# A change to a kernel

A Trainium2 kernel in Tile. Each change is traced through the code before it is run; then its result is given, and at the end why.

## The inputs

From the reference program:

~~~python
D_MODEL = 1024
BATCH = 1
SEQ = 2048
DEPTH = 1
D_INNER = D_MODEL
HEAD_DIM = 64
N_HEADS = D_INNER // HEAD_DIM
N_MIXERS = 2
GRID_W = 64
NA_ROWS = 8
NA_COLS = 16
NA_QBLOCK = 16
NA_KBLOCK = NA_QBLOCK + NA_COLS
DIL_PAIRS = ((128, 1), (512, 4), (2048, 16))
N_DIL_GROUPS = len(DIL_PAIRS)
RMS_EPS = 1e-6
NEG_INF = -1e30
kernel_name = "hybrid_natten_dilated_encoder"
_drawn_inputs = setup_inputs
def setup_inputs(seed: int = 0) -> dict:
    key = jax.random.key(seed)
    ks = jax.random.split(key, 10)
    f32 = jnp.float32
    n_in_a = 4 * D_INNER
    n_in_b = (3 * N_DIL_GROUPS + 1) * D_INNER
    return {
        "x": jax.random.normal(ks[0], (BATCH, SEQ, D_MODEL), f32),
        "norm_0": 1.0 + 0.02 * jax.random.normal(ks[1], (D_MODEL,), f32),
        "w_in_0": jax.random.normal(ks[2], (D_MODEL, n_in_a), f32) * D_MODEL ** -0.5,
        "rpb_0": 0.02 * jax.random.normal(ks[3], (N_HEADS, 2 * NA_ROWS - 1, 2 * NA_COLS - 1), f32),
        "w_out_0": jax.random.normal(ks[4], (D_INNER, D_MODEL), f32) * D_INNER ** -0.5,
        "norm_1": 1.0 + 0.02 * jax.random.normal(ks[5], (D_MODEL,), f32),
        "w_in_1": jax.random.normal(ks[6], (D_MODEL, n_in_b), f32) * D_MODEL ** -0.5,
        "w_out_1": jax.random.normal(ks[7], (D_INNER, D_MODEL), f32) * D_INNER ** -0.5,
        "norm_f": 1.0 + 0.02 * jax.random.normal(ks[8], (D_MODEL,), f32),
    }
def setup_inputs(seed=0):
    import zlib
    import numpy as np
    out = dict(_drawn_inputs(seed))
    spreads = {}
    factors = {'norm_0': 8.0, 'rpb_0': 24.106, 'norm_f': 8.985}
    for name, (base, spread) in spreads.items():
        noise = np.random.default_rng([zlib.crc32(name.encode()), seed]).standard_normal(out[name].shape)
        drawn = base * np.exp(spread * noise) if base else spread * noise
        out[name] = __import__('jax').numpy.asarray(drawn.astype(out[name].dtype))
    for name, factor in factors.items():
        out[name] = (out[name] * factor).astype(out[name].dtype)
    return out
~~~

## The kernel

This version passes the check below. Parts that the changes do not touch are left out, as marked.

~~~python
from contextlib import ExitStack
from types import SimpleNamespace
import numpy as np
import concourse.bass as bass
import concourse.tile as tile
from concourse import mybir
from concourse._compat import with_exitstack
from concourse.masks import make_identity
F32 = mybir.dt.float32
F32R = mybir.dt.float32r
BF16 = mybir.dt.bfloat16
I32 = mybir.dt.int32
# ... lines 13 to 16 left out
S, D, H, HD = 2048, 1024, 16, 64
ROWS, GW, KH, KW = 32, 64, 8, 16
NK = D // 128
NU = 4 * D // 256
NP = H // 2
EPS = 1e-6
ROOT = (0.703952253, 2.38924456)
ROOT_K = 2 * (2 * ROOT[0]) ** 2
NF_SCALE = -2 * ROOT[0] * 0.375 * ROOT_K ** 2
# ... lines 26 to 33 stand in the diff
TABLE_AT = {"mid": 0, "top": 1012, "end": 1748}
KINDS = {"q": 0, "k": 4, "v": 8, "g": 12}
def bias_tables(rpb):
    out = []
    for q0, k0, n in TABLES.values():
# ... lines 39 to 45 stand in the diff
                ok = (kr >= rs) & (kr < rs + KH) & (kc >= cs) & (kc < cs + KW)
                b = rpb[:, np.clip(kr - qr + KH - 1, 0, 2 * KH - 2), np.clip(kc - qc + KW - 1, 0, 2 * KW - 2)]
                got.append(np.where(ok, b, np.float32(NEG)).reshape(NP, 2, 32, -1))
            out.append(np.concatenate(got, axis=2).transpose(0, 2, 1, 3).reshape(NP, 128, -1))
    return np.concatenate(out, axis=2)
@with_exitstack
def build(ctx, tc, x, xr, xt, wg, bias, w_out, n0, nf, out):
    nc = tc.nc
    ctx.enter_context(tc.manual_schedule())
    dram = ctx.enter_context(tc.tile_pool(name="dram", bufs=1, space=DRAM))
    qd = [dram.tile([128, S], F32, name=f"qd{p}") for p in range(NP)]
    kd = [dram.tile([128, S], F32, name=f"kd{p}") for p in range(NP)]
    sgd = [dram.tile([128, S], F32, name=f"sgd{p}") for p in range(NP)]
    vd = [dram.tile([4, S, 128], F32, name=f"vd{u}") for u in range(2)]
    ogd = [dram.tile([128, 4, NP, 128], F32, name=f"ogd{T}") for T in range(4)]
# ... lines 61 to 64 left out
    def pool(name, bufs):
        p = ctx.enter_context(tc.tile_pool(name=name, bufs=bufs))
        return lambda shape, dt, nm: p.tile(shape, dt, name=nm, tag=name)
    one = ctx.enter_context(tc.tile_pool(name="one", bufs=1))
# ... lines 69 to 75 stand in the diff
    def vh(shape, dt, nm):
        if not vhalf:
# ... lines 78 to 83 stand in the diff
    pt = pool("pt", 1)
    mp = pool("mp", 10)
    ep = pool("ep", 2)
# ... lines 87 to 91 left out
    rbp = pool("rbp", 3)
    tiny = ctx.enter_context(tc.tile_pool(name="tiny", bufs=6))
# ... lines 94 to 99 left out
    for _ in range(8):
# ... lines 101 to 109 left out
    g0 = one.tile([128, NK], F32, name="g0")
    accs = [one.tile([128, 512], F32, name=f"acc{i}") for i in range(2)]
    nc.scalar.dma_start(g0, n0)
# ... lines 113 to 122 left out
    woh, wol = {}, {}
    quarters = {"B11": (0, 0), "B12": (0, 1), "B21": (1, 0), "B22": (1, 1)}
    def load_item(it):
        kind, a, b = it
# ... lines 127 to 135 left out
        kind, a, b = it
# ... lines 137 to 161 left out
    rows = {}
    def square(t, half, tile_):
        c = t // 4
        if c not in rows:
            rows[c] = tiny.tile([128, 8], F32, name="ss")
# ... lines 167 to 209 left out
    units_two = [(k, j) for j in range(3) for k in "kqg"]
# ... lines 211 to 217 left out
    end = len(halves)
# ... lines 219 to 234 left out
        kind, a, b = it
# ... lines 236 to 252 left out
        for _ in range(n):
# ... lines 254 to 264 left out
        while it in items[state["used"]:]:
# ... lines 266 to 273 left out
    def store(key, lag, f):
        n = len(later)
        while n and later[n - 1][0] > clock[0] + lag:
            n -= 1
        later.insert(n, (clock[0] + lag, key, f))
# ... lines 279 to 283 left out
    def must(*keys):
        assert all(k in written for k in keys), keys
        for n in range(len(later) - 1, -1, -1):
            if later[n][1] in keys:
                for _ in range(n + 1):
                    later.pop(0)[2]()
                break
# ... lines 291 to 294 left out
    def give(kind, hp, c, t, bank_=False):
        while sum(e[1][0] in "kqg" for e in later) > 1:
# ... lines 297 to 299 left out
        to, at = (lambda o: lay(kind, o), of(kind, t)) if bank_ else (lambda o: o, t)
# ... lines 301 to 340 left out
    def seven_products(us, c0, X1, also):
# ... lines 342 to 344 left out
        made, held = [0], []
# ... lines 346 to 373 left out
        def keep(n, home=None):
            kind = us[n][0]
            U[n, 1] = home or ep([128, 512], F32, "p1")
            nc.scalar.activation(lay(kind, U[n, 1]), of(kind, B[n, 1]), AF.Copy)
# ... lines 378 to 393 left out
        def scale_held():
# ... lines 395 to 397 left out
            held = None
# ... lines 399 to 488 left out
    def load_s(q, *js):
        for j in js:
            if q in vsp:
# ... lines 492 to 494 left out
                for i, t in enumerate(W[q, b]):
# ... lines 496 to 499 left out
    def split_s(q, *js):
        for j in js:
# ... lines 502 to 505 left out
            split_to(h, l, VR.pop((q, j)).rearrange("p (k c) -> p k c", c=256), None)
    def part_of_values(p, X, P, i):
        o = slice(i * 128, i * 128 + 128)
        for k in range(4):
            x, w = X[uses[P][1]][k], [a[:, k % 2] for a in W[w_of[P][k // 2]]]
            for m, (a, b) in enumerate(((x[0], w[0]), (x[0], w[1]), (x[1], w[0]))):
# ... lines 512 to 514 left out
    def stage_one():
        us = [("k", j) for j in range(4)] + [(k, j) for j in range(4) for k in "qg"]
        X1 = {f: [(xs([128, 512], F32R, "h"), xs([128, 512], F32R, "l")) for _ in range(4)]
              for f in ("B11", "B21", "B22")}
# ... lines 519 to 525 stand in the diff
                 "T4": [(mp, 512)] * 2 + [(qp, 512)] * 2 + [(vh, 512)] * 4}
        def load(f, *ks):
            for k in ks:
                load_x(0, f, k, land[f][k])
        def split(f, t, ks, scale=None):
            for k in ks:
                if f[0] == "T":
                    X1.setdefault(f, []).append(tuple(place_of(a) for a in slots[f][2 * k:2 * k + 2]))
                split_to(*X1[f][k], land[t][k], gain(scale, k) if isinstance(scale, str) else scale)
# ... lines 535 to 540 left out
        def square_rows(c, hs):
            for h in hs:
                t, j = 4 * c + h // 2, h % 2
                square(t, j, rows_in.pop((t, j)))
# ... lines 545 to 551 stand in the diff
                o = 512 * (b + h)
                nc.sync.dma_start(VS[f], wg[KINDS["v"] + 2 * u + a, :, o:o + 512])
        def value_sum(j, f):
# ... lines 555 to 558 left out
            if f in vsd:
                store(("vs", f, j), 3, lambda: nc.sync.dma_start(vsd[f][j], s))
        def value_split(j, f):
            h, l = ev([128, 512], F32R, "vsh"), ev([128, 512], F32R, "vsl")
            split_to(h, l, VS[f], None)
            for i, s in enumerate((h, l)):
                store(("vs", f, j, i), 5, lambda i=i, s=s: nc.sync.dma_start(vsp[f][j, i], s.bitcast(F32)))
        def ask_rows(m):
            more_rows[m] = xp([128, 512], F32, "row"), xp([128, 512], F32, "row")
            for j in range(2):
                nc.sync.dma_start(more_rows[m][j], xr[(8 + m) * 128:(9 + m) * 128, 512 * j:512 * j + 512])
        def square_more(m):
            for j, t in enumerate(more_rows.pop(m)):
# ... lines 572 to 577 left out
        seven = seven_products(us, 0, X1, None)[2]
        made = [0]
        def forms(to):
            while made[0] <= min(to, len(seq) - 1):
                seven.form(*seq[made[0]])
                made[0] += 1
        todo = {}
        def on(i, f, *a):
            todo.setdefault(i, []).append((f, a))
        then = []
        def step(i):
            n, P = seq[i]
            seven.product(n, P)
            now, then[:] = then[:], []
# ... lines 592 to 598 stand in the diff
                f(*a)
        def first_values(k, ts=(0, 1, 2, 3)):
            x = X1["B%d1" % (k // 4 + 1)][k % 4]
            h, l = W[0, k // 2][0][:, k % 2], W[0, k // 2][1][:, k % 2]
            for m, (a, b) in enumerate(((x[0], h), (x[0], l), (x[1], h))):
# ... lines 604 to 609 left out
        def sums(*ks):
            for k in ks:
                a, b, c = land["x11"][k], land["x12"][k], land["x22"][k]
                nc.scalar.activation(b, b, AF.Copy, scale=gain("x12", k))
# ... lines 614 to 616 left out
        def sums4(*ks):
            for k in ks:
                d = land["x21"][k]
                nc.vector.scalar_tensor_tensor(d, d, gain("x21", k), land["x11"][k], op0=OP.mult, op1=OP.subtract)
        def first_out(n):
            kind, j = us[n]
            evac(kind, 2 * j, 0, seven.B[n, 2], then)
        parts_ = slice(0, 256), slice(256, 512)
        load_v0(0, 0, 0, cols=parts_[0], by=nc.scalar)
        load_x(0, "x11", 0, land["x11"][0], parts_[0])
        nc.scalar.activation(tiny.tile([128, 8], F32, name="t")[:, :1], ones[:, :1], AF.Sqrt)
        load_v0(0, 1, 0, cols=parts_[0])
        load_x(0, "x11", 0, land["x11"][0], parts_[1])
# ... lines 630 to 636 left out
        for n in range(2):
            seven.load(n, "A11", qp)
# ... lines 639 to 748 left out
        on(16, seven.sum, 1, "S4")
# ... lines 750 to 752 left out
        on(23, seven.scale_held)
        def ask_pair(a):
            spot = mkp([128, 3, 512], F32, "raw")
            for i, f in enumerate(("A21", "A22", "A11")):
                seven.load(a, f, lambda *_: spot[:, i])
        for a in (2, 4):
# ... lines 759 to 761 left out
            for f in ("A21", "A22", "A11"):
                on(d[1], seven.load, b, f)
            for i, n in ((2, a), (3, b)):
                on(d[i], seven.load, n, "A12")
            for i, n, f in ((4, a, "S1"), (4, a, "S2"), (5, b, "S1"), (5, b, "S2"), (6, a, "S3"), (7, b, "S3"), (8, a, "S4"), (9, b, "S4")):
                on(d[i], seven.sum, n, f)
        for n in range(E, len(us)):
            b = C + 7 * (n - E)
            d = (-9, -6 if n == E else -7, -7, -6, -5, -3)
            for f in ("A21", "A22", "A11"):
                on(b + d[0], seven.load, n, f)
            on(b + d[1], seven.load, n, "A12")
            for i, f in zip(d[2:], ("S1", "S2", "S3", "S4")):
                on(b + i, seven.sum, n, f)
# ... lines 776 to 788 left out
            for d, f in ((7, "S3"), (8, "S2")):
                on(C + 9 * j + d, value_split, j, f)
# ... lines 791 to 797 stand in the diff
                spot2 = mkp([128, 3, 512], F32, "spot")
                L2[f] = [spot2[:, k] for k in range(3)] + [lp([128, 512], F32, "land")]
            else:
                L2[f] = [(xp if f == "x21" else vh)([128, 512], F32, "land") for _ in range(4)]
# ... lines 802 to 806 left out
        def split2(f, x, *ks):
            for k in ks:
                X2.setdefault(f, []).append((xs([128, 512], F32R, "h"), xs([128, 512], F32R, "l")))
# ... lines 810 to 823 left out
        def give_v(u, t, p, add):
# ... lines 825 to 829 left out
            store(("v", u, t), 8, lambda: nc.sync.dma_start(dst, v.rearrange("p (h d) -> p h d", h=4)))
        def late_value(P, i):
# ... lines 832 to 837 left out
            if P in (6, 7):
                U = U2 if P == 6 else U3
                U[i] = (ev if P == 6 else xp)([128, 512], F32, "u%d" % P)
                nc.vector.tensor_tensor(U[i], p, U1[i], OP.add)
            else:
                give_v(int(P != 3), i if P == 4 else 4 + i, p, {5: U3, 4: U1, 3: U2}[P][i])
        plan = {
# ... lines 845 to 860 left out
            (3, 0): [(split_v, 0, 0, 0), (split_v, 0, 1, 0), (load_next, "x12"), (load_v0, 0, 0, 2), (load_v0, 0, 1, 2)],
# ... lines 862 to 865 left out
        for P in (6, 7, 5, 4, 3):
# ... lines 867 to 873 left out
    def stage_two():
        x12, x11, x21 = L2["x12"], L2["x11"], L2["x21"]
        x22 = [xp([128, 512], F32, "land") for _ in range(4)]
# ... lines 877 to 879 left out
        slots = {"T2": [(mp, 512)] * 8,
                 "T3": [(sp, 512)] * 2 + sixth[:5] + [(qp, 512)],
                 "T4": [(vh, 512)] * 4 + [(mp, 512)] * 2 + [sixth[5], (lp, 512)]}
        OW = {}
        def out_rows(k):
            def g():
                if k % 2:
                    spot = mkp([128, 3, 512], F32, "ow")
# ... lines 888 to 894 stand in the diff
            return g
        def out_sum(k, f):
# ... lines 897 to 901 left out
        def out_split(k, f):
            def g():
# ... lines 904 to 906 left out
                for i, s in enumerate((h, l)):
                    store(("ow", f, k, i), 5, lambda i=i, s=s: nc.sync.dma_start(wod[f][:, k, i], s.bitcast(F32)))
            return g
        def o(k, *fs):
            return [(out_sum if f[0] == "+" else out_split)(k, "T" + f[-1]) for f in fs]
        sums_at = {}
        for k in range(4):
            n = 2 * k - 8
            for i, f in enumerate([out_rows(k), None, *o(k, "+1", "=1", "+3", "=3", "+2", "=2", "+4", "=4")]):
                if f:
                    sums_at[n + i // 7, i % 7] = f
        def also(n, i):
            if (n, i) in sums_at:
                sums_at[n, i]()
            if n == 0:
# ... lines 922 to 936 stand in the diff
            nc.vector.scalar_tensor_tensor(to, ps, 0.5, u, op0=OP.mult, op1=OP.add)
        def give_v(u, t, ps, add):
            v = ev([128, 512], F32, "v")
            half(v, ps, add)
            dst = vd[u].rearrange("h n d -> n h d")[t * 128:t * 128 + 128]
# ... lines 942 to 947 stand in the diff
                    B[Q, i] = B[P, i]
# ... lines 949 to 955 stand in the diff
            elif P == 6:
                U2[i] = ev([128, 512], F32, "u2")
                half(U2[i], ps, U1[i])
            elif P == 7:
                U3[i] = xp([128, 512], F32, "u3")
                half(U3[i], ps, U1[i])
            elif P == 5:
                give_v(1, 12 + i, ps, U3[i])
            elif P == 4:
                give_v(1, 8 + i, ps, U1[i])
# ... lines 966 to 971 left out
        def sum3(*ks):
            for k in ks:
                T3[k] = xs([128, 512], F32, "t3")
                nc.vector.tensor_tensor(T3[k], x22[k], x12[k], OP.subtract)
# ... lines 976 to 979 left out
        def sum1(*ks):
            for k in ks:
                nc.vector.tensor_tensor(x12[k], x12[k], x11[k], OP.subtract)
# ... lines 983 to 985 left out
        def form(f, x, *ks):
            for k in ks:
# ... lines 988 to 991 left out
                X2.setdefault(f, []).append((h, l))
                split_to(h, l, x[k], None)
        all4 = (0, 1, 2, 3)
        plan = {
            (1, 0): [(split_v, 0, 0, 2), (split_v, 0, 1, 2)],
            (1, 1): [(split_v, 0, 0, 3), (split_v, 0, 1, 3), (norm, "x12", x12, *all4)],
# ... lines 998 to 1007 left out
            (7, 0): [(form, "T1", x12, 0, 1)],
            (7, 1): [(split_s, "S1", 0, 1)],
            (7, 2): [(split_s, "S1", 2, 3), (form, "T1", x12, 2, 3)],
# ... lines 1011 to 1024 left out
        for P in (1, 2, 6, 7, 5, 4, 3):
# ... lines 1026 to 1036 left out
    def projections():
        for n, (kind, j, ph, c) in enumerate(halves):
            state["half"] = n
            w = (KINDS[kind] + j, ph)
            for a in range(2):
                if n == len(halves) - 5 and a == 0:
                    for k in range(RES_EARLY):
# ... lines 1044 to 1053 stand in the diff
                give(kind, 2 * j + a, c, p, True)
# ... lines 1055 to 1075 stand in the diff
        def queries():
            QT[p, T] = qp([128, 512], F32, "q")
# ... lines 1078 to 1134 stand in the diff
            for s in range(2):
                places[half, s] = both[s][:, 256 * half:256 * half + WIDE * n]
            for h in range(4):
# ... lines 1138 to 1154 stand in the diff
            for s in range(2):
                o = 2 * half + s
                nc.scalar.activation(xs_[s], xs_[s], AF.Exp, bias=st[:, o:o + 1], scale=-1.0,
                                     accum_out=st[:, 4 + o:5 + o])
    def normalise(i, both=False, between=None):
        st = ST.pop(i)
        nc.vector.reciprocal(st[:, 8:12], st[:, 4:8])
        _, T, quad = pairs[i]
# ... lines 1163 to 1169 stand in the diff
                    nc.scalar.activation(t, t, AF.Copy, scale=st[:, o:o + 1])
                else:
                    nc.gpsimd.tensor_scalar(t, t, st[:, o:o + 1], 1.0, op0=OP.mult, op1=OP.mult)
        if between:
# ... lines 1174 to 1180 stand in the diff
            ph = [bank(512, f"ph{h}") for h in range(2)]
            at = (2 - b) * k
            for quad in range(2):
                for half in range(2):
                    for s in range(2):
                        for h in range(2):
                            q = slice(64 * h, 64 * h + 64)
                            o = s * 256 + half * 128 + quad * 64
                            nc.tensor.transpose(ph[h][:k, o:o + 64], X[quad, half, s][q, at:at + k], ident[q, q])
            for h in range(2):
                o, i_ = t[:k, b, :, h::2], ph[h][:k].rearrange("p (s n c) -> p s n c", s=2, c=64)
                if h:
# ... lines 1193 to 1203 stand in the diff
        for strip in range(8):
            for g0, g1 in [(0, 2), (2, 3)] if strip == 1 else [(max(strip - 1, 0), min(strip + 2, 8))]:
# ... lines 1206 to 1211 left out
                                     moving, start=strip == 0, stop=strip == 7, skip_group_check=True)
        del VT[p, T]
        og = ev([128, 512], F32, "og")
        nc.vector.tensor_tensor(og, o, SG.pop((p, T)), OP.mult)
        def keep():
            nc.sync.dma_start(ogd[T][:, :, slot(T, p)], og.rearrange("p (i q) -> p i q", i=4))
            written.add(("og", p, T))
            stored_at[p, T] = clock[0]
        store(("og", p, T), 4, keep)
    late = {}
    def late_loads():
        for j in range(2):
            nc.sync.dma_start(accs[j], bass.AP(tensor=nf.tensor, offset=nf.offset + 512 * j,
                                               ap=[[0, 128], [1, 512]]))
            store(("nf", j), 36, lambda j=j: nc.scalar.activation(accs[j], accs[j], AF.Copy, scale=float(D) ** 0.5 * NF_SCALE))
        late["nf"] = accs
    RES, G, Y = {}, {}, {}
    tiles = S // 128
    def og_ready(n):
        T = n // 4
        return all(("og", p, T) in written and clock[0] - stored_at[p, T] >= 12 for p in range(NP))
    def load_og(n):
        T, i = divmod(n, 4)
        must(*[("og", p, T) for p in range(NP)])
        G[n] = t = wp([128, NK, 128], F32, "ograw")
        nc.sync.dma_start(t, ogd[T][:, i])
    def load_res(n, j):
        RES[n, j] = rbp([128, 512], F32, "xr")
        nc.sync.dma_start(RES[n, j], x[n * 128:n * 128 + 128, 512 * j:512 * j + 512])
    def split_og(n):
        t = G[n]
        state["event"] = clock[0]
        h, l = wp([128, NK, 128], F32R, "gh"), wp([128, NK, 128], F32R, "gl")
        for j in range(2):
            s = slice(4 * j, 4 * j + 4)
            nc.scalar.activation(h[:, s], t[:, s], AF.Copy)
            nc.vector.tensor_tensor(l[:, s], t[:, s], h[:, s].bitcast(F32), OP.subtract)
        G[n] = [(h[:, i], l[:, i]) for i in range(NK)]
    squared = [0]
    def add_rows(n, j, ps):
        xr = RES.pop((n, j))
# ... lines 1253 to 1257 left out
        if n == tiles - 1:
# ... lines 1259 to 1261 left out
            for k, s in enumerate(cut):
# ... lines 1263 to 1324 left out
    def run_roots(most=99):
        while roots and most and (roots[0][0] <= clock[0] or ended[0]):
            most -= 1
            _, n, root, scale, send = roots.pop(0)
            root()
            rooted.append((n, scale, send))
    def run_scales():
        while rooted:
            n, scale, send = rooted.pop(0)
            scale()
            store(("y", n), 18, send)
    turns_ = [(0, 0), (1, 0), (2, 0), (0, 1), (1, 1), (2, 1), (3, 0), (3, 1)]
    place = {}
    for k, (n, j) in enumerate(turns_):
        place.setdefault(n, k)
    ready = dict(loaded=2, split=1, res=RES_EARLY)
    def rows_due():
        n = ready["split"]
        return (n < ready["loaded"] and "turn" in ready and place[n] <= ready["turn"] + 3 and now() - late["loaded_at"][n] >= 40 \
                and sum(1 if hasattr(g, "rearrange") else 2 for g in G.values()) <= 6)
    def split_rows():
        n = ready["split"]
        if rows_due():
            split_og(n)
            ready["split"] += 1
            return True
    def outputs():
# ... lines 1352 to 1355 left out
        def ahead(k, i=0):
            n = ready["loaded"]
            if n < PLAIN and place[n] <= k + 4 and og_ready(n):
                load_og(n)
# ... lines 1360 to 1365 left out
            if ended[0] and n < ready["loaded"] and place[n] <= k + 2 and now() - loaded_at[n] >= 28:
                split_og(n)
                ready["split"] += 1
        for k, (n, j) in enumerate(turns_):
            while n >= ready["loaded"]:
                ahead(k)
                if n >= ready["loaded"]:
                    yield None
            while n >= ready["split"]:
                split_og(ready["split"])
                ready["split"] += 1
            p = bank(512, "po")
            who = {slot(n // 4, q): q for q in range(NP)}
            for i in range(NK):
                gh, gl = G[n][i]
                q = who[i]
                while (q, j) not in woh:
                    consume(1, True)
                if k < 6 and i % 2 == 0:
                    consume(1)
                nc.tensor.matmul(p, gh, woh[q, j], start=(i == 0), stop=False)
                yield 1
                nc.tensor.matmul(p, gl, woh[q, j], start=False, stop=False)
                yield 1
                nc.tensor.matmul(p, gh, wol[q, j], start=False, stop=(i == NK - 1))
                yield 1
                ahead(k, i)
            while k >= ready["res"]:
                more_rows()
            add_rows(n, j, p)
# ... lines 1396 to 1398 left out
    PAIRS = [(n, n + 1) for n in range(PLAIN, tiles - 2, 2)] + [(tiles - 1, tiles - 2)]
# ... lines 1400 to 1403 left out
    def land(where, homes):
        for (f, k, i), h in zip(where, homes):
            TF.setdefault(f, [[None, None] for _ in range(4)])[k][i] = h
            nc.sync.dma_start(h.bitcast(F32), wod[f][:, k, i])
# ... lines 1408 to 1417 stand in the diff
        for f in ("A21", "A22"):
            load_rows_of(1, f, vh)
        for m in range(LEADERS):
            load_rest_of(m)
        land([("T2", k, i) for k in range(4) for i in range(2)], [a[k, 1] for k in range(4) for a in (woh, wol)])
        for f in ("A21", "A22"):
            load_rows_of(2, f, qp)
    def land_T4():
        land(parts7[17:], sixths() + [sp([128, 512], F32R, "t")])
    def load_rows_of(m, f, home=None):
        n, half = PAIRS[m][int(f[1]) - 1], int(f[2]) - 1
        T, i = divmod(n, 4)
        must(*[("og", p, T) for p in range(NP) if slot(T, p) // 4 == half])
        A[m, f] = (home or raw)([128, 512], F32, "raw")
        nc.sync.dma_start(A[m, f].rearrange("p (k q) -> p k q", k=4), ogd[T][:, i, 4 * half:4 * half + 4])
    def form_rows(m, P):
        src = A[m, uses[P][0]]
        F[m, P] = t = wp([128, 2, 512], F32R, "f")
        nc.scalar.activation(t[:, 0], src, AF.Copy)
        nc.vector.tensor_tensor(t[:, 1], src, t[:, 0].bitcast(F32), OP.subtract)
    def sum_rows(m, f):
        a, b, o = {"S1": ("A21", "A22", OP.add), "S2": ("S1", "A11", OP.subtract),
                   "S3": ("A11", "A21", OP.subtract), "S4": ("A12", "S2", OP.subtract)}[f]
        A[m, f] = xp([128, 512], F32, "s") if f in ("S1", "S2") else A[m, {"S3": "A21", "S4": "S2"}[f]]
        nc.vector.tensor_tensor(A[m, f], A[m, a], A[m, b], o)
    def load_rest_of(m):
        n = PAIRS[m][0]
        RES[n, 0] = rbp([128, 512], F32, "xr")
# ... lines 1446 to 1448 left out
    def second_p1(m, src):
        V[m] = rbp([128, 512], F32, "xp1")
        nc.scalar.activation(V[m], src, AF.Copy)
        add_rest(PAIRS[m][1], 1, V[m])
    def rows_product(m, P):
        n0, n1 = PAIRS[m]
        if P in (1, 6, 5):
# ... lines 1456 to 1458 left out
        t = F.pop((m, P))
        f = uses[P][1]
        for k in range(4):
            c = slice(k * 128, k * 128 + 128)
            xh, xl = TF[f][k]
            for i, (a, b) in enumerate(((0, xh), (0, xl), (1, xh))):
# ... lines 1465 to 1467 left out
        if P == 1:
            U[m, 1] = (xp if m == 2 else ep)([128, 512], F32, "p1")
# ... lines 1470 to 1472 left out
        elif P == 2:
            add_rows(n0, 0, B[m, 2])
        elif P in (6, 7):
            U[m, P] = xp([128, 512], F32, "u")
# ... lines 1477 to 1490 left out
    def rows_by_seven():
        for f, (r, c) in plain_of.items():
            TF[f] = [(woh[4 * r + k, c], wol[4 * r + k, c]) for k in range(4)]
# ... lines 1494 to 1500 left out
        def on(i, f, *a):
            todo.setdefault(i, []).append((f, a))
# ... lines 1503 to 1518 left out
        for i, s in enumerate(seq):
# ... lines 1520 to 1524 left out
        for i, (m, P) in enumerate(seq):
            rows_product(m, P)
            for d in sorted(todo):
                if d <= i:
                    for f, a in sorted(todo.pop(d), key=lambda e: e[0] is form_rows):
                        f(*a)
    cycles = len(order)
    dense, end_of_it = 13.5, 24
    amount = [dense] * 25
# ... lines 1534 to 1544 stand in the diff
    alive = [True]
    def feed(n, calm=0):
        credit[0] += n
        while credit[0] > 0 or credit[0] > -calm_debt and clock[0] - state["event"] < calm:
# ... lines 1549 to 1561 left out
    def later_loads(fs, lag, step):
        for k, f in enumerate(fs):
            store(("load",), lag + k * step, f)
    def all_loads():
        while any(e[1][0] == "load" for e in later):
            later.pop(0)[2]()
    def begin(m):
        all_loads()
        quiet[0] = False
        if m >= 1:
            later_loads([lambda: load_sg(*order[m - 1])], 1, 0)
        if m == cycles - 1:
            later_loads([land_first], 1.5, 0)
            later_loads([lambda f=f, i=i: load_rows_of(i, f) for i in ((2, 0, 1) if PLAIN <= 6 else (0, 1)) for f in ("A11", "A12")], 10, 0.5)
        if m == cycles:
            later_loads([land_rest], 4, 0)
        if m < cycles:
            later_loads([lambda: load_v(*order[m])], 4, 0)
# ... lines 1580 to 1587 stand in the diff
    make_x()
    for m in range(cycles + 1):
        a = amount[m] - 8
        begin(m)
        feed(HEAD)
        if m:
            due_here = []
            quiet[0] = True
            if a < 12 and m > 8 and m % 2:
                normalise(2 * m - 1, True, lambda: due_here.append(split_rows() or consume(1, turn=True)))
# ... lines 1598 to 1603 left out
            for k in range(3):
                if m == 1 and k == 2:
                    pass
                elif a > 12 or not any(due_here) and (k < 1 or k < 2 and m > 8 and m % 2 == 0):
                    got = split_rows()
                    due_here.append(got)
# ... lines 1610 to 1621 left out
        if m == cycles:
            all_loads()
            feed(6)
            while next(outs, 0) != 0:
# ... lines 1626 to 1647 left out
def kernel(**inputs):
# ... lines 1649 to 1651 left out
    xp = x.reshape(4, 8, 8, 8, D).transpose(0, 2, 1, 3, 4).reshape(S, D)
# ... lines 1653 to 1667 left out
    args = [nc.dram_tensor(f"in_{n}_dram", a.shape, mybir.dt.from_np(a.dtype), kind="ExternalInput").ap()
            for n, a in arrays.items()]
    args.append(nc.dram_tensor("out_0_dram", (S, D), F32, kind="ExternalOutput").ap())
# ... lines 1671 to 1675 left out
~~~

## The check

Each version is built for the chip and then run in the instruction-level simulator with its race detector on. The run must end, and the outputs must be finite and agree with the reference within bounds. A version can fail by a data race, a semaphore race, a deadlock, NaN or inf, wrong values, a read of memory that it has not written, or a refusal by the build. The simulator fills memory that was never written with NaN and refuses most reads of bytes that still belong to an earlier tile. Tile gives a tile its slot at its first write; tiles of one tag take their slots in the order in which the code first writes them, while other ready work may be reordered; a deadlock over slots is found when the kernel is built.

## Change 1, to the kernel above

~~~diff
--- before.py
+++ after.py
@@ -26,8 +26,8 @@
 NEG = -1e30
 RES_BUFS, RES_EARLY = 3, 1
 PLAIN = 4
-KEY_ROWS = [(0, 11), (4, 19), (12, 27), (20, 32)]
-HALF_ROWS = [[(0, 8), (0, 11)], [(0, 11), (4, 11)], [(0, 11), (4, 11)], [(0, 11), (4, 8)]]
+FRAME, TALL = [0, 4, 12, 17], 15
+HALF_ROWS = [[(0, 8), (0, 11)], [(0, 11), (4, 11)], [(0, 11), (4, 11)], [(3, 11), (7, 8)]]
 TABLES = {"mid": (8, 4, 11), "top": (0, 0, 8), "end": (28, 24, 8)}
 WIDE = 23
 FIRST = [0, 0, 1, 2, 3, 4, 5, 6]
@@ -39,7 +39,7 @@
         for quad in range(2):
             got = []
             for g in range(4 * quad, 4 * quad + 4):
-                qr, col, kr, c = np.ogrid[q0:q0 + 4, :8, k0:k0 + n, :WIDE]
+                qr, col, c, kr = np.ogrid[q0:q0 + 4, :8, :WIDE, k0:k0 + n]
                 qc, kc = g * 8 + col, 8 * FIRST[g] + c
                 rs = np.clip(qr - KH // 2, 0, ROWS - KH)
                 cs = np.clip(qc - KW // 2, 0, GW - KW)
@@ -69,7 +69,7 @@
     xs = pool("xs", 32)
     wp = pool("wp", 8)
     raw = pool("raw", 6)
-    kp = pool("kp", 2)
+    kp = pool("kp", 1)
     qp = pool("qp", 2)
     vp = pool("vp", 2)
     vhalf = []
@@ -78,6 +78,12 @@
             t = vp([128, 1024], dt, nm)
             vhalf.extend((t[:, :512], t[:, 512:]))
         return vhalf.pop(0)
+    khalf = []
+    def kh(shape, dt, nm):
+        if not khalf:
+            t = kp([128, 2048], dt, nm)
+            khalf.extend((t[:, :512], t[:, 1024:1536]))
+        return khalf.pop(0)
     sp = pool("sp", 2)
     xp = pool("xp", 8)
     mkp = pool("mkp", 1)
@@ -519,7 +525,7 @@
         spot = mkp([128, 3, 512], F32, "spot")
         land = {f: [p([128, n], F32, "land")[:, :512] for _ in range(4)]
                 for f, p, n in (("x22", xp, 512), ("x11", vh, 512))}
-        land["x12"] = [rbp([128, 512], F32, "land") for _ in range(2)] + [kp([128, 1024], F32, "land")[:, :512] for _ in range(2)]
+        land["x12"] = [rbp([128, 512], F32, "land") for _ in range(2)] + [kh([128, 512], F32, "land") for _ in range(2)]
         sixth = sixths()
         land["x21"] = [spot[:, k] for k in range(3)] + [lp([128, 512], F32, "land")]
         slots = {"T1": [(xs, 512)] * 8, "T2": [(mp, 512)] * 8, "T3": [(sp, 512)] * 2 + sixth,
@@ -545,7 +551,7 @@
         VS = {}
         def value_rows(j):
             spot = mkp([128, 3, 512], F32, "vs")
-            homes = [spot[:, k] for k in range(3)] + [kp([128, 1024], F32, "vs")[:, :512]]
+            homes = [spot[:, k] for k in range(3)] + [kh([128, 512], F32, "vs")]
             a, b = j % 2, j // 2
             for f, u, h in (("A21", 1, 0), ("A22", 1, 2), ("A11", 0, 0), ("A12", 0, 2)):
                 VS[f] = homes.pop()
@@ -592,7 +598,7 @@
             if i >= 2 * E:
                 seven.after(n, P, then)
             elif P == 1:
-                seven.keep(n, kp([128, 1024], F32, "p1")[:, :512] if n > 3 else accs[n - 2] if n > 1 else None)
+                seven.keep(n, kh([128, 512], F32, "p1") if n > 3 else accs[n - 2] if n > 1 else None)
             for f in now:
                 f()
             for f, a in todo.pop(i, ()):
@@ -791,7 +797,7 @@
         U1, U2, U3, VB = {}, {}, {}, {}
         def load_u1():
             for t in range(4):
-                U1[t] = accs[t] if t < 2 else ep([128, 512], F32, "u1") if t == 2 else kp([128, 1024], F32, "u1")[:, :512]
+                U1[t] = accs[t] if t < 2 else ep([128, 512], F32, "u1") if t == 2 else kh([128, 512], F32, "u1")
                 nc.sync.dma_start(U1[t], vu1[t])
         def load_next(f):
             if f == "x11":
@@ -888,7 +894,7 @@
                     homes = [spot[:, i] for i in range(3)]
                 else:
                     homes = [rbp([128, 512], F32, "ow") for _ in range(2)]
-                homes += [kp([128, 1024], F32, "ow")[:, :512] for _ in range(4 - len(homes))]
+                homes += [kh([128, 512], F32, "ow") for _ in range(4 - len(homes))]
                 for q, (r_, c_) in quarters.items():
                     OW[q] = homes.pop()
                     nc.sync.dma_start(OW[q], w_out[(4 * r_ + k) * 128:(4 * r_ + k + 1) * 128, c_ * 512:c_ * 512 + 512])
@@ -922,15 +928,15 @@
                 if i == 0:
                     load_ahead()
                 elif i == 1:
-                    for f in load_bias(0, 0):
+                    for f in load_bias(*order[0]):
                         f()
                 if i in (1, 2, 3, 4):
                     consume(1)
                 if i == 5:
                     consume(2)
                 if i == 3:
-                    load_k(0, 0)()
-                    load_q(0, 0)()
+                    load_k(*order[0])()
+                    load_q(*order[0])()
         ahead, run, _ = seven_products(units_two, 2, X2, also)
         U1, U2, U3, B = {}, {}, {}, {}
         def half(to, ps, u):
@@ -942,6 +948,8 @@
             written.add(("v", u, t))
             store(("v", u, t), 8, lambda: nc.sync.dma_start(dst, v.rearrange("p (h d) -> p h d", h=4)))
         def values_product(P, i):
+            if P == 1 and i == 2:
+                khalf.clear()
             if P in (1, 6, 5):
                 B[P, i] = bank(512, "pv")
                 for Q in {1: (2,), 6: (7, 4), 5: (3,)}[P]:
@@ -949,7 +957,7 @@
             ps = B[P, i]
             part_of_values(ps, X2, P, i)
             if P == 1:
-                U1[i] = ep([128, 512], F32, "u1") if i < 2 else kp([128, 1024], F32, "u1")[:, :512]
+                U1[i] = ep([128, 512], F32, "u1") if i < 2 else kh([128, 512], F32, "u1")
                 nc.scalar.activation(U1[i], ps, AF.Copy, scale=0.5)
             elif P == 2:
                 evac_v(0, 8 + i, ps)
@@ -1044,10 +1052,9 @@
                         load_res(*turns_[k])
                 if n == len(halves) - 1:
                     if a == 0:
-                        load_og(0)
-                        load_og(1)
+                        store(("ogl",), 20, lambda: (load_og(0), load_og(1)))
                     else:
-                        store(("og0",), 9, lambda: split_og(0))
+                        store(("og0",), 19, lambda: split_og(0))
                 consume(1)
                 p = yield from group(w, a, c, n)
                 state["event"] = clock[0]
@@ -1055,21 +1062,26 @@
             state["done_halves"] = n + 1
     KT, VT, QT, EM, SG = {}, {}, {}, {}, {}
     stored_at = {}
-    order = [(p, 0) for p in range(NP)] + [(p, T) for p in range(NP) for T in (1, 2)] + [(p, 3) for p in range(NP)]
+    order = [(p, T) for p in range(NP) for T in (1, 0)] + [(p, T) for p in range(NP - 2) for T in (2, 3)]
+    order += [(NP - 2, 2), (NP - 1, 2), (NP - 1, 3), (NP - 2, 3)]
     pairs = [(p, T, quad) for p, T in order for quad in range(2)]
     lastp = {T: p for p, T in order}
     def slot(T, p):
         return 7 if p == lastp[T] else p - (p > lastp[T])
+    PARTS = {1: (4, 19, 8), 0: (0, 4, 0), 2: (12, 28, 0), 3: (28, 32, 0)}
     def load_k(p, T):
-        r0, r1 = KEY_ROWS[T]
-        n = (r1 - r0) * GW
-        must(*[("k", p, c) for c in range(r0 // 8, (r1 + 7) // 8)])
+        r0, r1, more = PARTS[T]
+        base = 12 * (T > 1)
+        a, b = r0 * GW, r1 * GW + more
+        must(*[("k", p, c) for c in range(a // 512, (b + 511) // 512)])
         def keys():
-            KT[p, T] = t = kp([128, 1024], F32, "kt")
-            more = 8 * (r1 < ROWS)
-            if not more:
-                nc.gpsimd.memset(t[:, n:n + 8], 0.0)
-            nc.sync.dma_start(t[:, :n + more], kd[p][:, r0 * GW:r1 * GW + more])
+            if T in (1, 2):
+                khalf.clear()
+                KT[p, T // 2] = (kp([128, 2048], F32, "kt") if p % 2 == 0 else mkp([128, 1536], F32, "kt"))[:, :1344]
+            t = KT[p, T // 2]
+            if T == 2:
+                nc.gpsimd.memset(t[:, 1280:1288], 0.0)
+            nc.sync.dma_start(t[:, a - base * GW:b - base * GW], kd[p][:, a:b])
         return keys
     def load_q(p, T):
         must(("q", p, T))
@@ -1078,57 +1090,52 @@
             nc.sync.dma_start(QT[p, T], qd[p][:, T * 512:T * 512 + 512])
         return queries
     def load_v(p, T):
-        r0, r1 = KEY_ROWS[T]
+        r0, r1 = FRAME[T], FRAME[T] + TALL
         must(*[("v", p // 4, t) for t in range(r0 // 2, (r1 + 1) // 2)])
         rows = vd[p // 4][p % 4].rearrange("(r c s) d -> c r s d", c=8, s=8)[:, r0:r1]
         VT[p, T] = t = vp([128, 1024], F32, "vt").rearrange("p (s d) -> p s d", s=8)
-        nc.sync.dma_start(t[:8 * (r1 - r0)], rows)
+        nc.sync.dma_start(t[:8 * TALL], rows)
     def load_sg(p, T):
         must(("g", p, T))
         SG[p, T] = sp([128, 512], F32, "sgt")
         nc.sync.dma_start(SG[p, T], sgd[p][:, T * 512:T * 512 + 512])
-    kinds_of = lambda T: {0: ("top", "mid"), 3: ("mid", "end")}.get(T, ("mid", "mid"))
+    kinds_of = {0: ("top", "mid"), 1: ("mid", "mid"), 2: ("mid", "mid"), 3: ("mid", "end")}
+    BRINGS = {0: "top", 1: "mid", 2: "mid", 3: "end"}
     def load_bias(p, T):
         fs = []
-        for kind in dict.fromkeys(kinds_of(T)):
-            w = 2 * WIDE * TABLES[kind][2]
-            for quad in range(2):
-                t = mp([128, 512], F32, "em")[:, :w]
-                for half in range(2):
-                    if kinds_of(T)[half] == kind:
-                        EM[p, T, quad, half] = [t[:, :w // 2], t[:, w // 2:]]
-                o = TABLE_AT[kind] + quad * w
-                fs.append(lambda t=t, o=o, w=w: nc.sync.dma_start(t, bias[p, :, o:o + w]))
-        if T == 1:
-            for quad in range(2):
-                for half in range(2):
-                    EM[p, 2, quad, half] = EM[p, 1, quad, half]
+        kind = BRINGS[T]
+        w = 2 * WIDE * TABLES[kind][2]
+        EM[p, T // 2, kind] = []
+        for quad in range(2):
+            t = mp([128, 512], F32, "em")[:, :w]
+            EM[p, T // 2, kind].append([t[:, :w // 2], t[:, w // 2:]])
+            o = TABLE_AT[kind] + quad * w
+            fs.append(lambda t=t, o=o, w=w: nc.sync.dma_start(t, bias[p, :, o:o + w]))
         return fs
     X, PT, ST = {}, {}, {}
-    def height(T):
-        return KEY_ROWS[T][1] - KEY_ROWS[T][0]
-    def by_column(t, half, T):
-        u, n = HALF_ROWS[T][half]
-        return t[:, :WIDE * height(T)].rearrange("p (c r) -> p c r", r=height(T))[:, :, u:u + n]
+    def by_column(t, rows):
+        return t[:, :WIDE * TALL].rearrange("p (c r) -> p c r", r=TALL)[:, :, rows[0]:rows[0] + rows[1]]
+    held = [None, None]
     def make_x():
         for half in range(2):
             for quad in range(2):
                 for s in range(2):
-                    X[quad, half, s] = xp([128, 512], F32, f"x{s}")
-        clear_x(0)
+                    X[quad, half, s] = t = xp([128, 512], F32, f"x{s}")[:, :24 * TALL]
+                    nc.gpsimd.memset(t, 0.0)
+            held[half] = HALF_ROWS[order[0][1]][half]
     def clear_x(T):
-        R = height(T)
+        stale = []
+        for half in range(2):
+            (u0, n0), (u1, n1) = held[half], HALF_ROWS[T][half]
+            held[half] = u1, n1
+            stale += [(half, a, b - a) for a, b in ((u0, min(u0 + n0, u1)), (max(u0, u1 + n1), u0 + n0)) if a < b]
         for quad in range(2):
-            for half, (u, n) in enumerate(HALF_ROWS[T]):
-                a, b = (0, u) if u else (n, R)
+            for half, a, n in stale:
                 for s in range(2):
-                    t = X[quad, half, s]
-                    nc.gpsimd.memset(t[:, WIDE * R:(WIDE + 1) * R], 0.0)
-                    if a < b:
-                        nc.gpsimd.memset(t[:, :WIDE * R].rearrange("p (c r) -> p c r", r=R)[:, :, a:b], 0.0)
+                    nc.gpsimd.memset(by_column(X[quad, half, s], (a, n)), 0.0)
     def scores(i, between=None):
         p, T, quad = pairs[i]
-        kt, qt = KT[p, T], QT[p, T]
+        kt, qt = KT[p, T // 2], QT[p, T]
         both = [bank(512, f"s{s}") for s in range(2)]
         places = {}
         for half, (u, n) in enumerate(HALF_ROWS[T]):
@@ -1138,17 +1145,18 @@
                 g = 4 * quad + h
                 for s in range(2):
                     a = slice(s * 64, s * 64 + 64)
-                    o = u * GW + 8 * FIRST[g]
+                    o = (FRAME[T] + u - 12 * (T > 1)) * GW + 8 * FIRST[g]
                     nc.tensor.matmul(places[half, s][h * 32:h * 32 + 32], qt[a, g * 64 + half * 32:g * 64 + half * 32 + 32],
                                      kt[a, o:o + n * GW].rearrange("p (r c) -> p r c", c=GW)[:, :, :WIDE],
                                      start=True, stop=True, skip_group_check=True)
         ST[i] = st = tiny.tile([128, 12], F32, name="st")
         for half, (u, n) in enumerate(HALF_ROWS[T]):
-            xs_ = [by_column(X[quad, half, s], half, T) for s in range(2)]
-            flat = lambda t: t.rearrange("p (r c) -> p r c", c=WIDE)
+            xs_ = [by_column(X[quad, half, s], HALF_ROWS[T][half]) for s in range(2)]
+            table = EM[p, T // 2, kinds_of[T][half]][quad]
             for s in range(2):
                 o = 2 * half + s
-                nc.vector.tensor_tensor_reduce(xs_[s].rearrange("p c r -> p r c"), flat(places[half, s]), flat(EM[p, T, quad, half][s]), -1.0, 1e38,
+                nc.vector.tensor_tensor_reduce(xs_[s], places[half, s].rearrange("p (r c) -> p c r", c=WIDE),
+                                               table[s].rearrange("p (c r) -> p c r", c=WIDE), -1.0, 1e38,
                                                OP.add, OP.min, st[:, o:o + 1])
             if between and half == 0:
                 between()
@@ -1163,7 +1171,7 @@
         for half in range(2):
             for s in range(2):
                 o = 8 + 2 * half + s
-                t = by_column(X[quad, half, s], half, T)
+                t = by_column(X[quad, half, s], HALF_ROWS[T][half])
                 if both and half:
                     nc.vector.tensor_scalar(t, t, st[:, o:o + 1], None, op0=OP.mult)
                 elif both and s:
@@ -1174,7 +1182,7 @@
             between()
     def turns(m):
         p, T = order[m]
-        k = 8 * (KEY_ROWS[T][1] - KEY_ROWS[T][0])
+        k = 8 * TALL
         PT[m] = pt([128, 3072], F32, "pta")
         t = PT[m].rearrange("p (s b n c) -> p b s n c", s=2, b=3, c=64)
         for b in range(3):
@@ -1193,11 +1201,11 @@
                     nc.vector.tensor_copy(o, i_)
                 else:
                     nc.scalar.activation(o, i_, AF.Copy)
-        if m + 1 < cycles and order[m + 1][0] == 0 and order[m + 1][1] in (1, 3):
+        if m + 1 < cycles:
             clear_x(order[m + 1][1])
     def values(m):
         p, T = order[m]
-        k = 8 * (KEY_ROWS[T][1] - KEY_ROWS[T][0])
+        k = 8 * TALL
         o = bank(512, "o")
         vt = VT[p, T]
         t = PT.pop(m)
@@ -1408,10 +1416,11 @@
     parts7 = [(f, k, i) for f in ("T3", "T1", "T4") for k in range(4) for i in range(2)]
     def land_first():
         spot = mkp([128, 3, 512], F32R, "t")
-        land(parts7[:10], [spot[:, i] for i in range(3)] + [kp([128, 1024], F32R, "t")[:, :512]] +
+        land(parts7[:9], [spot[:, i] for i in range(3)] +
              [mp([128, 512], F32R, "t") for _ in range(4)] + [p([128, 512], F32R, "t") for p in (sp, lp)])
     def land_rest():
-        land(parts7[10:17], [kp([128, 1024], F32R, "t")[:, :512]] + [mp([128, 512], F32R, "t") for _ in range(6)])
+        khalf.clear()
+        land(parts7[9:17], [kh([128, 512], F32R, "t") for _ in range(2)] + [mp([128, 512], F32R, "t") for _ in range(6)])
         for f in ("A21", "A22"):
             load_rows_of(0, f, vh)
     def land_T2():
@@ -1534,11 +1543,9 @@
     first = 16
     amount[0] -= first / 2
     amount[1] += first
-    for m in range(8, 24):
-        amount[m] += 1.5 if m % 2 == 0 else -1.5
     calm_debt = 3
     HEAD = 5
-    amount += [(96 * (12 - len(units_two)) + 48 * PLAIN - sum(amount) - first - end_of_it) / (cycles - 25)] * (cycles - 25) + [end_of_it]
+    amount += [(96 * (12 - len(units_two)) + 48 * PLAIN - sum(amount) - first - end_of_it) / (cycles - 25)] * (cycles - 25) + [end_of_it - 6]
     fill = projections()
     outs = outputs()
     credit = [0.0]
@@ -1580,8 +1587,7 @@
         if m + 1 < cycles:
             nx = order[m + 1]
             later_loads([load_q(*nx), load_k(*nx)], 7, 5)
-            if (*nx, 0, 0) not in EM:
-                later_loads(load_bias(*nx), 3, 1.5)
+            later_loads(load_bias(*nx), 3, 1.5)
     stage_one()
     stage_two()
     attending[0] = True
~~~

### Trace

1. The hunks in order.
- `FRAME, TALL = [0, 4, 12, 17], 15` replaces `KEY_ROWS`; HALF_ROWS[3] becomes `[(3, 11), (7, 8)]`.
- `bias_tables` writes column-major (c, kr).
- `kp` goes to one slot; `kh` hands out two 512-column parts of a [128, 2048] tile. Stage uses of `kp` become `kh`.
- `load_bias`, `load_k` and `load_q` in `also` take `order[0]`; `khalf.clear()` appears in `values_product`, `load_k` and `land_rest`.
- `load_og` at the last half moves into `later`.
- `order`, `load_k`, `load_v`, `load_bias`, `by_column`, `make_x`, `clear_x`, `scores`, `turns`, `values` follow the new frames.
- `land_first` takes 9, `land_rest` 8; the amounts change.

2. Frames. Row starts are clip(qr-4, 0, 24). T=0: half 0 has rows 0..3, keys 0..7, (0, 8); half 1 has rows 4..7, starts 0..3, keys 0..10, (0, 11). T=1: query rows 8..15; half 0 keys 4..14, frame 4, (0, 11); half 1 keys 8..18, (4, 11). T=2: keys 12..22 and 16..26, frame 12. T=3: query rows 24..31; half 0 keys 20..30, frame 17 + 3 = 20, 11 rows; half 1 starts all 24, keys 24..31, 17 + 7 = 24, 8 rows. Tables "mid" (8, 4, 11) and "end" (28, 24, 8) agree. These hold.

3. Bias layout. `np.ogrid[q0:q0+4, :8, :WIDE, k0:k0+n]` gives c on axis 2 and kr on axis 3; the reshape `(NP, 2, 32, -1)` yields c*n + kr. The reader uses `"p (c r) -> p c r", c=WIDE`, so r = n. PSUM is (r, c) rearranged to p c r, and the output is [128, 23, n]. Shapes match; offsets 2·23·11·2 = 1012 and 1012 + 736 = 1748 match TABLE_AT.

4. Key tile. For order, p=0: (0,1), (0,0), (1,1), (1,0), ..., (7,0), then (0,2), (0,3), ..., (5,3), (6,2), (7,2), (7,3), (6,3). PARTS[1] = (4, 19, 8): a=256, b=1224, columns 256..1223 with base 0. PARTS[0]: columns 0..255. Does the T=1 read reach an unwritten column? Half 1 reads o = (4+4)·64 + 8·6 = 560, with 11 rows and 23 columns: last is 560 + 640 + 22 = 1222. Written to 1223. T=0 half 1: 48 + 640 + 22 = 710, written. But `kt[a, o:o + n*GW]` at o=560 ends at 1264, within 1344; only accessed columns are read after slicing.

5. T=2: PARTS (12, 28, 0), base 12: columns 0..1023. Memset of 1280..1287. T=2 half 1: o = 4·64+48 = 304, last 304+640+22 = 966. T=3: columns 1024..1279; half 0 o = (17+3-12)·64+48 = 560, last 1222; half 1 o = 12·64+48 = 816, last 816+448+22 = 1286, covered by the memset. The slice ends at 816+512 = 1328, inside 1344. The DMA ends at 1280 and the memset starts there. T=3's keys use the T=2 tile, so T=2 must come first; order respects this, and for p=6 with (6,2), (7,2), (7,3), (6,3) both tiles live at once: p=6 in kp, p=7 in mkp.

6. Does T=1 waiting on chunks matter? `must` for T=1: a//512 = 0, (1224+511)//512 = 3, so chunks 0, 1, 2 must be in `written`. For order[0] = (0,1) during `also`, `load_k` asserts ("k",0,0..2) and `load_q` asserts ("q",0,1). The passing call was T=0, rows 0..11 with n=704, chunks 0 and 1. Here chunk 2 is needed at `(n, i)` with n==0, i==3 of stage two. Stage one uses `seven_products(us, 0, ...)` and stage two `seven_products(units_two, 2, ...)`. With `us` having all four k units and each seven product pair covering c0 and c0+1, stage one writes chunks 0 and 1 of k for every p. Chunk 2 comes from stage two with c0=2, whose first unit is ("k", 0).

7. When does that unit finish? `also(n, i)` is called with n running from -8 (`n = 2 * k - 8`, `sums_at[n + i // 7, i % 7]`) and n==0 the first units_two unit. Its items i = 0..6 appear to be that unit's products, so i==3 would fall after some of unit 0's outputs. Is ("k", 0, 2) written by i==3? Sequence in the values loop of stage two is `(1, 2, 6, 7, 5, 4, 3)`; product 1 with 2 completes one quadrant. In stage one `first_out` evacuates `evac(kind, 2 * j, 0, seven.B[n, 2], then)`, so product 2 gives hp=2j at c0; in stage two that is p=0, chunk 2. ("k", 0, 2) is given after product 2, with `must` flushing its store if `written` was already set, as in `give_v`, where `written.add` precedes `store`. The position of `also` inside the unit is left out, yet i==3 is after product index 1 or 2. The assert holds on this reading.

8. ("q", 0, 1): T=1 is chunk 1 of q, made in stage one for all four j. `load_v(0,1)` needs t from 2 to 9 (FRAME 4, 19 → range(2, 10)); u=0 tiles 8.. come from P=2 with `evac_v(0, 8 + i, ps)`, so 8 and 9 exist after stage two's values. The passing order's second item had not needed them first, but `begin(0)` runs after `stage_two()`. For T=0, t = 0..7. For T=3, (17,32): range(8,16). For T=2, (12,27): range(6,14). Tile t spans two rows; row 17 is in tile 8. All covered. `load_sg` T=1 needs g chunk 1.

9. Late parts: `halves` are for what units_two omits: units_two has j = 0..2 of k, q, g. So j=3 (p=6, 7) at chunks 2 and 3 is in `halves`, whose order is left out. The new order wants k chunk 2 for p=6 at position 12 (T=1) and p=7 at 14; the old order reached (6,1) at position 8+12 = 20. Does `halves` produce ("k", 6, 2) by m=11's `begin`? `feed` drives projections by `amount`, dense 13.5 for 25 cycles before the adjustments to the first two; 96·(12-9) = 288 matmuls, and at least 13.5 × 11 = 148.5 by m=11's `begin`. `halves` is 3 kinds × 2 × 2 = 12 halves of 48 consumes if j=3 with both ph... each half yields two p, 24 matmuls apiece. 148.5 covers three halves, so ("k", 3, ·, c=2) must be among the first three. Its definition is not printed (211–217), and the diff leaves it untouched. The list with k first satisfies it.

10. Slot pressure on `kp`, one slot. p=0 uses kp, p=1 mkp, p=2 kp. A tile for p=2 is loaded in `begin(m)` for m+1=4, written after p=0's reads at m=1 are traced; Tile waits. `mkp` has one slot as well: p=1's tile is [128,1536], matching 3×512. Between p=7 (7,0) and (0,2): kp was p=6, done. End: (7,2) in mkp at 29, (7,3) at 30, (6,3) at 31. `land_first` runs at m == cycles-1 = 31 and takes mkp; (7,3)'s scores belong to index 30, traced before the pending loads at begin(31) pop? With lag 1.5 it is a DMA whose slot waits for released readers; scores(30) may be traced within cycle 30, since step m normalises pairs 2m-1. `land_rest` takes kp after order 31 has been scored, at begin(32). Both match the old positions.

11. `kh` leftovers: stage one's x12 uses 2, value_rows 1 each for j of 4, keeps for n>3, `load_u1` 1, out_rows 1 for odd k and 2 for even k. With one slot, a pair is live until both halves release. Old kp had two independent slots, each released singly; here a new tile waits for both halves. Could half A be written after the next tile? The list pops second half first, then first, so the next tile opens only on the third request. A cycle arises where a half has an access that comes after the third request in code and is held behind it, as on an in-order engine; with two old slots, the third request likewise followed release of one tile, but now it demands release of both halves. In `out_rows(0)`, rows use the pair, `out_rows(1)` takes a new tile first half, `out_rows(2)` takes its second half and a new tile's first half while `out_rows(2)`'s own second half is still needed: both homes of k=2 lie across tiles.

12. Run that by hand. `homes += [kh ... for _ in range(4 - len(homes))]`: k=0 takes 2 halves, k=1 takes 1, k=2 takes 2, k=3 takes 1. Parity entering matters. If khalf is empty: k=0: tile A both. k=1: B.second. k=2: B.first, then tile C, one slot, whose first write waits for B's release. B.first is OW's quarter of k=2, and C its sibling; pops give B12/B11 order: `homes.pop()` sends the last kh to B11, so C is written by B11's DMA first, while B.first is written for B12 afterwards. C's first write needs B released, and B's last access is later in the code, needing k=2's sums of B11 with others: a cycle.

13. `k % 2` selects the spot branch for odd k: 3 homes, one `kh`; even k: 2 rbp homes, two `kh`. If instead one half is left on entry, k=0 already crosses: leftover, then a new tile. Hence either parity crosses unless a clear intervenes. Count of draws before: lines between 888 and 894 are the diff's own context and 889–893 are seen only partly, `load_u1` draws one. Is there an asymmetry that `kh` does not see? `load_u1` holds U1[3] for stage one values, and `values_product` clears at P==1, i==2, implying a leftover of one half then. Draw total 2+1+2+1 = 6 from stage two is even, so odd parity on entry leaves one, matching that clear: entry odd means k=0 crosses, k=1 takes the second of a pair, k=2 a whole pair, k=3 one.

14. Stage-one parity: x12 2, value_rows j=0..3 4 draws, keeps n>3 for 12 units 8 draws, U1[3] 1: total 15, odd. So on entry one half remains, of the tile holding U1[3]. k=0: homes = [rbp, rbp, V.second or first leftover, new tile N half]. First pop is N (B11): its DMA is N's first write and needs the U1 tile released; the second pop (B12) writes the leftover half of that U1 tile afterwards. The old tile's release depends on all its accessors, the B12 DMA and its reads among them; that DMA is issued after N's DMA on the same sync queue. That is a circular wait, unless out_rows runs in another order: k=0 is at (-8, 0), and B11 is first in `quarters`.

15. Check the count: `value_rows(j)` has a=j%2, b=j//2, so j=0..3; `on(C + 9 * j + d, ...)` agrees, with its loop bound left out. `keep` runs when `i < 2E` and P==1, so only n < E units (and n>3) draw; E is left out, with units paired as `for a in (2, 4)` and b=a+1, then `range(E, ...)`, giving E=6. So n=4 and 5: 2 draws, still even. Total 2+2+4+1 = 9, odd. Parity stands.

16. Forecast: the attention frames close; the riskiest new mechanism is the one-slot pair `kh`. The `out_rows(0)` crossing puts N's first write ahead of the last use of the tile it must replace, on every schedule. A slot deadlock found by the build is expected, with the unprinted draw counts as the doubt.

Verdict before the run: it deadlocks (chance of passing: 35 in 100).

### Result

The version deadlocked.

~~~text
DeadlockException: Deadlock detected!
Tile ow_4413 (needed by I-4414, InstDMACopy from kernel.py::900) is waiting for a slot of tag 'kp' of pool 'kp' (bufs=1); all of that tag's slots are held by ow_4088.
If the tiles on a line above must be live at the same time, raise bufs= for their tag or give some of them another tag.
  line 1677, in kernel: with tile.TileContext(nc) as tc:
~~~

## Trying a fix

Step 12's even case fits. `ow_4088`, the holder, is likely k=1's pair, whose second half k=2 still writes; `ow_4413`, written by `I-4414`, is k=2's new pair. A leftover from step 14 would not be named ow. Even k must start a pair; clearing there needs no extra slot.

~~~diff
--- before.py
+++ after.py
@@ -894,4 +894,5 @@
                     homes = [spot[:, i] for i in range(3)]
                 else:
+                    khalf.clear()
                     homes = [rbp([128, 512], F32, "ow") for _ in range(2)]
                 homes += [kh([128, 512], F32, "ow") for _ in range(4 - len(homes))]
~~~

With the clear, k=0 and k=2 each take both halves of one tile, and k=1 and k=3 open a tile for one half. A row's sums and splits are scheduled to end before the next row starts, so each tile can be released, and `load_k` drops the last half. Space is unchanged. The message names only one wait, so a later slot cycle over `kp` or `mkp`, or wrong values in the new frames, may still be hidden. Chance of passing: 72 in 100.

The patched version gave wrong values.

~~~text
output 0 (1, 2048, 1024): relative error 3.517e-01 (under 2e-2 is asked for); farthest at (0, 1942, 659): 20.872915267944336 for -14.9674654006958
~~~

### A second try, on top of the first

The first fault is gone: the build and the run end, and a second fault now shows. The message's position 1942 lies in row 30, so T=3. The change ends `order` with (7, 3), (6, 3), which makes `lastp[3]` 6; `slot(3, 7)` is then 6 and `slot(3, 6)` is 7. `keep` stores the heads in `ogd[3]` in that swapped order. `outputs` maps slots back through `who`, but its `turns_` cover only rows of T=0; `load_rows_of` loads four slots as they lie and `rows_product` pairs them with `TF[f][k]`, whose plain blocks are `woh[4 * r + k, c]`. So heads 6 and 7 meet each other's weights. Before, every `lastp` was 7 and `slot` the identity. The repair can make `slot` fixed; changing `order` instead would disturb the hand-over of `kp` and `mkp`.

~~~diff
--- before.py
+++ after.py
@@ -1069,5 +1069,5 @@
     lastp = {T: p for p, T in order}
     def slot(T, p):
-        return 7 if p == lastp[T] else p - (p > lastp[T])
+        return p
     PARTS = {1: (4, 19, 8), 0: (0, 4, 0), 2: (12, 28, 0), 3: (28, 32, 0)}
     def load_k(p, T):
~~~

Slots for T 0 to 2 stay as they were, and T=3 stores 6 and 7 in the places that the weight blocks expect. `who` stays consistent, and both heads remain in half 1, so the `must` calls ask for the same keys. No tile, byte count or order of instructions changes. The frames, tables, clears and key columns recount correctly for all four T, so the remaining risk is a second numeric slip in a left-out line. Chance of passing: 90 in 100.

The patched version passed the check.

The run confirms both patches together; no run tested the `slot` edit without the clear, and the patched version was not run on a chip. They cure both faults. The clear gives up one unused half, no overlap that the printed lines show. `lastp` now serves nothing printed. That `khalf` is empty on entry was a guess at left-out lines. "heads 6 and 7" should read head pairs: `NP` is 8 for 16 heads.

## Why change 1 failed

A single-slot tile is released only after the accesses to both of its halves. `values_product` clears `khalf` at `P == 1 and i == 2` and then draws two halves, so the list is empty before `out_rows` starts if no left-out line draws again; the holder's name bears this out, since one leftover half would have made k=0 cross from a tile not named `ow`. Requests of 2, 1, 2, 1 halves then cross tiles at k=2. `OW[q] = homes.pop()` gives the new tile to `"B11"` first, while the older tile's half goes to `"B12"`, later in the code. The slot thus waits for accesses behind its own waiter. Before the change `kp` had two slots and each request was its own tile.

The second rule: where products pair operands by position, rows must be stored in the order of the weight blocks, or the reader must map them back. `slot` depended on which head pair ended `order`. `outputs` follows it through `who`; `load_rows_of` and `rows_product` do not. Only an order that ended every T with pair 7 had protected them.

On a chip. The build stops while the instructions are being ordered, so no program exists and nothing reaches a chip.

The trace in hindsight. Step 12 decided the deadlock: from an empty `khalf`, k=2 crosses tiles. The final step placed it in the wrong call.
Step 11, "pops second half first": `pop(0)` gives `t[:, :512]` first; step 12's `B.second` and `B.first` are swapped likewise.
Step 9, "12 halves of 48 consumes": that makes 576, while its own total of 288 makes six halves.
Step 13, "889–893 are seen only partly": the diff prints lines 888 to 894 whole.
Steps 13 to 15, "entry odd", "on entry one half remains" and "Parity stands": the clear plus two `U1` draws likely leave zero, and the holder is an `ow` tile, not `u1`.
Step 16, "The `out_rows(0)` crossing": it is k=2.
Step 7, "n==0 the first units_two unit": likely the last, since nine units fit -8 to 0.
Steps 7, 9 and 15 rested on left-out lines.
Steps 5 and 10 noted the swapped end of `order` but followed it only through the key tiles. Its effect on `lastp`, `slot` and the stored rows of T=3 was not traced, and that was the second fault. The frames, bias layout and key columns of steps 2 to 5 held in the patched version's run.

To carry over. When separate buffers become halves of one single-slot tile, run the allocator by hand over the request counts (here 2, 1, 2, 1), with every clear, and check whether one call holds a leftover half while its first write opens the next tile. When an order changes, follow every value derived from it, such as `lastp`, to each reader.
